# A change to a kernel

A Trainium2 kernel in raw Bass. Each change is traced through the code before it is run; then its result is given, and at the end why.

## The inputs

From the reference program:

~~~python
D_MODEL = 1024
BATCH = 1
SEQ = 512
DEPTH = 2
N_A_LAYERS = DEPTH // 2
N_B_LAYERS = DEPTH - N_A_LAYERS
D_SSM = D_MODEL
SSM_GROUP = 16
N_GROUPS = D_SSM // SSM_GROUP
STATE = 64
N_HEADS = 16
HEAD_DIM = 64
D_ATT = N_HEADS * HEAD_DIM
D_FF = 2816
CONV_W = 3
Q_BLOCK = 128
EPS = 1e-6
DT_MIN = 1e-3
DT_MAX = 1e-1
CTX_LEN = 256
GRID_W = 64
ROPE_BASE = 10000.0
GQA_HEADS = 8
GQA_KV_HEADS = 2
GQA_HEAD_DIM = 64
MLA_HEADS = 8
MLA_Q_RANK = 256
MLA_KV_RANK = 128
MLA_NOPE_DIM = 64
MLA_ROPE_DIM = 32
MLA_V_DIM = 64
ATTN_WIDTH = GQA_HEADS * GQA_HEAD_DIM + MLA_HEADS * MLA_V_DIM
ATTN_SPLITS = (GQA_HEADS * GQA_HEAD_DIM, GQA_KV_HEADS * GQA_HEAD_DIM, GQA_KV_HEADS * GQA_HEAD_DIM,
               MLA_Q_RANK, MLA_KV_RANK, MLA_ROPE_DIM, ATTN_WIDTH)
ATTN_IN = (GQA_HEADS + 2 * GQA_KV_HEADS) * GQA_HEAD_DIM + MLA_Q_RANK + MLA_KV_RANK + MLA_ROPE_DIM + ATTN_WIDTH
HY_WIDTH = D_MODEL
HY_ORDER = 2
HY_SHORT = 3
HY_BANDS = 16
HY_EMB = 1 + 2 * HY_BANDS
HY_FFN = 64
def setup_inputs(seed=0):
    out = dict(first_inputs(seed))
    for name, value in second_inputs(seed + 1).items():
        if name != "x":
            out[name + "_2"] = value
    return out
def setup_inputs(seed=0):
    import zlib
    import numpy as np
    out = dict(_drawn_inputs(seed))
    spreads = {}
    factors = {'norm_mix': 5.403,
     'norm_ffn': 2.794,
     'norm_kv': 5.363,
     'norm_final': 2.871,
     'ssm_a_re': 8.0,
     'ssm_b_re': 3.208,
     'ssm_b_im': 3.172,
     'ssm_c_re': 3.218,
     'ssm_c_im': 3.164,
     'ffn_conv_b': 8.0,
     'ctx_2': 3.129,
     'ada_b_2': 4.483,
     'norm_w_2': 4.952,
     'attn_q_norm_2': 8.0,
     'attn_k_norm_2': 8.0,
     'mla_q_norm_2': 8.0,
     'mla_kv_norm_2': 8.0,
     'hy_conv_b_2': 21.495,
     'hy_ffn_b1_2': 4.393,
     'hy_ffn_b2_2': 3.472,
     'hy_freq_2': 8.0}
    for name, (base, spread) in spreads.items():
        noise = np.random.default_rng([zlib.crc32(name.encode()), seed]).standard_normal(out[name].shape)
        drawn = base * np.exp(spread * noise) if base else spread * noise
        out[name] = __import__('jax').numpy.asarray(drawn.astype(out[name].dtype))
    for name, factor in factors.items():
        out[name] = (out[name] * factor).astype(out[name].dtype)
    return out
~~~

## The kernel

This version passes the check below. Parts that the changes do not touch are left out, as marked.

~~~python
from contextlib import ExitStack
import numpy as np
import concourse.bass as bass
from concourse import mybir
ALU = mybir.AluOpType
ACT = mybir.ActivationFunctionType
AX = mybir.AxisListType
F32 = mybir.dt.float32
F32R = mybir.dt.float32r
P = 128
D = 1024
KT = D // P
# ... lines 13 to 24 left out
PANEL = 8 * 256
SLOTS = 4
# ... lines 27 to 38 left out
for _name, _w in (("mix0", 8), ("mix1", 8), ("ffn0", 8), ("ffn1", 8), ("kv", 8), ("final", 8), ("nw0", 8),
# ... lines 40 to 44 left out
NCOLS = _n
MATS = {n: i for i, n in enumerate(("ident", "ones", "negtri", "negones", "blk", "rope", "later"))}
def build(nc, A, out):
    ctx = ExitStack()
    with ctx:
# ... lines 50 to 53 left out
        X = sb("X", KT * L)[:, :].rearrange("p (k t) -> p k t", k=KT)
        mats = sb("mats", len(MATS) * P)
        cols = sb("cols", NCOLS)
# ... lines 57 to 62 left out
        with nc.sbuf_tensor("Hb", [P, KT * L], F32) as Hb, nc.sbuf_tensor("ring", [P, SLOTS * PANEL], F32) as ring, \
                nc.sbuf_tensor("big", [P, BIG], F32) as big:
            pass
        with nc.sbuf_tensor("h_hi", [P, KT * L], F32R) as h_hi, nc.sbuf_tensor("raw", [P, 4 * HALF], F32) as raw, \
                nc.sbuf_tensor("h_lo", [P, KT * L], F32R) as h_lo, nc.sbuf_tensor("f_hi", [P, FT * L], F32R) as f_hi, \
                nc.sbuf_tensor("f_lo", [P, FT * L], F32R) as f_lo, nc.sbuf_tensor("w_hi", [P, 2 * HALF], F32R) as w_hi, \
                nc.sbuf_tensor("w_lo", [P, 2 * HALF], F32R) as w_lo, \
                nc.sbuf_tensor("ffn_buf", [P, BIG - 2 * FT * L - 4 * HALF], F32) as ffn_buf:
            pass
        with nc.sbuf_tensor("fore", [P, KT * L + SLOTS * PANEL + 26624], F32), \
                nc.sbuf_tensor("tail", [P, BIG - 26624], F32R) as tail:
            pass
        ctx.enter_context(nc.sbuf_tensor("rest", [P, KT * L + SLOTS * PANEL + BIG], F32))
        H = Hb[:, :].rearrange("p (k t) -> p k t", k=KT)
# ... lines 77 to 80 left out
        def col(n, i=0, r=P):
            return cols[0:r, COLS[n] + i:COLS[n] + i + 1]
        bank_full = [sem(f"bank_full{b}") for b in range(8)]
        bank_free = [sem(f"bank_free{b}") for b in range(8)]
        slot_full = [sem(f"slot_full{s}") for s in range(SLOTS)]
        raw_full = [sem(f"raw_full{s}") for s in range(4)]
        S = {n: sem(n) for n in (
            "consts_in", "x_in0", "x_in1", "x_in2", "x_in3", "ssm_in", "sq_ready", "sq_used", "h_ready", "x_ready",
            "dve_step", "act_step", "pool_step", "ssm_par_act", "ba_ready", "pw_ready", "hid_one", "d_in", "ada_in0",
            "ada_in1", "w_hi", "w_lo", "w_read", "h_raw", "yt_hi", "h_hi", "h_lo", "gate_hi", "ada_step",
            "ada_sums", "masks_ready", "ca_ready", "bbz_ready", "x_states", "k_diag", "t_zero", "t_in0", "t_in_pool0", "t_in1", "t_in_pool1", "t_in2", "t_in_pool2", "t_in3", "t_in_pool3",
            "conv_base", "silu_ready", "ln_ready", "sp_raw", "cum_done", "s_lat",
            "rn_ready", "ctx_ready", "lat_scaled", "x_normed", "sq_sum",
            "ks_hi", "ks_both", "qs_hi", "qs_both", "qs_last",
            "q_split", "k_split", "q_both0", "q_both1", "q_both2", "q_both3", "k_both",
            "w3_in", "conv_done", "lo_done", "k_rest", "q_low",
            "v_read",
# ... lines 98 to 104 stand in the diff
        freed, filled, last_release, tile = [0] * 8, [0] * 8, [None] * 8, {}
        turn = [0]
        def take(pe, key, bank=None, n=1, release=None):
            if bank is None:
                bank = turn[0] % 8
                turn[0] += 1
            for r in {last_release[b] for b in range(bank, bank + n)} - {None}:
                pe.wait_ge(*r)
            filled[bank] += 1
            if release is None:
                freed[bank] += 1
                release = (bank_free[bank], freed[bank])
            for b in range(bank, bank + n):
                last_release[b] = release
            assert key not in tile, key
            tile[key] = (bank, filled[bank], release)
            return psum[:, bank:bank + n, :] if n > 1 else psum[:, bank, :]
# ... lines 122 to 124 left out
        def full(key):
            return bank_full[tile[key][0]], tile[key][1]
        def free(key):
            return tile[key][2]
        def fills(ins, key):
            ins.then_inc(bank_full[tile[key][0]], 1)
# ... lines 131 to 133 left out
        loads, occupant, loaded, ring_turn = [], [[] for _ in range(SLOTS)], [0] * SLOTS, [0]
        def panel(pe, src, kts, width=256):
            s = ring_turn[0] % slots_used[0]
            ring_turn[0] += 1
            loads.append([src, ring[:, s * PANEL:s * PANEL + kts * width], slot_full[s], occupant[s]])
            loaded[s] += 16
            pe.wait_ge(slot_full[s], loaded[s])
            return s, ring[:, s * PANEL:s * PANEL + kts * width].rearrange("p (k n) -> p k n", k=kts)
        def panel_done(s, after):
            occupant[s] = [after]
# ... lines 144 to 155 left out
        def half_panel(pe, src, kts):
            n = len(half_read)
            half_width.append(kts * P)
            after = raw_after[n % 4] if n - half_first[0] < 4 else [(S["w_lo"], n - 3)]
            loads.append([src, raw[:, (n % 4) * HALF:(n % 4) * HALF + kts * P], raw_full[n % 4], after])
# ... lines 161 to 167 left out
        def leave_halves(h_read):
# ... lines 169 to 171 left out
            ring_turn[0] = 0
# ... lines 173 to 199 left out
        AP = ring[:, 3 * PANEL:3 * PANEL + 2048].rearrange("p (a j r g) -> p a j r g", a=2, j=SIZE, r=2)
# ... lines 201 to 203 left out
        BBZ = ring[:, 2 * PANEL:3 * PANEL].rearrange("p (r g h) -> p r g h", r=2, g=GH)
# ... lines 205 to 221 left out
        SM = small[:, :].rearrange("p (a g) -> p a g", g=32)
# ... lines 223 to 274 left out
        WT = [Hb[:, 0:ZW], Hb[:, ZW:2 * ZW], Hb[:, 2 * ZW:3 * ZW], ring[:, 2 * PANEL:2 * PANEL + ZW]]
# ... lines 276 to 334 left out
        def norm_src(name):
# ... lines 336 to 349 left out
            return [X[:, k, :] for k in range(KT)], L, "ones", D
        R_RELEASE = {"final": ("x_normed", 8), "nw0": ("lat_scaled", 8), "ctx": ("ctx_ready", 8),
                     "final2": ("out_done", 8)}
        WIDE_NORMS = ("mix0", "ffn0", "kv", "ffn1", "ctx", "nw0", "nw1", "final2")
        SUMMED = {"ffn0": 8, "kv": 16, "ffn1": 24, "nw0": 40, "nw1": 58, "final2": 66}
        def sq_of(name, k):
            if name in ("mix0", "ffn0", "ffn1"):
# ... lines 357 to 384 left out
        def _(pe):
            n_sq = [0]
            nh = [0]
            def keep_clock(n, bank=None):
                b = turn[0] % 8 if bank is None else bank
# ... lines 390 to 393 left out
            def sum_product(o, w, v, first, last):
                for j in range(4):
                    i = pe.matmul(o[32 * j:32 * j + 32, 0:P], w, v[:, j * P:(j + 1) * P], start=first, stop=last,
                                  skip_group_check=True)
                return i
            def sums_before(name):
                o = take(pe, ("norm", name))
# ... lines 401 to 405 left out
            def sums_last(name):
# ... lines 407 to 409 left out
                fills(sum_product(ps(("norm", name)), w, sq_of(name, KT - 1), False, True), ("norm", name))
            def factor(name):
                def mid(t):
# ... lines 413 to 415 left out
                    if t == 1:
                        if name == "kv":
                            o = take(pe, ("rc", name))
                            pe.wait_ge(S["rn_ready"], WIDE_NORMS.index(name) + 1)
                            fills(pe.transpose(o[:, 0:P], rows_of(name), mat("ident")), ("rc", name))
                        spread(name)
                return mid
            def norm(name):
                src, n, m, _ = norm_src(name)
                o = take(pe, ("norm", name))
                for k in range(len(src)):
                    pe.wait_ge(S["sq_ready"], n_sq[0] + 1)
                    n_sq[0] += 1
                    if name in WIDE_NORMS:
                        for j in range(n // P):
                            i = pe.matmul(o[32 * j:32 * j + 32, 0:P], mat("ones")[:, 0:32],
                                          sq_of(name, k)[:, j * P:(j + 1) * P], start=k == 0, stop=k == len(src) - 1, skip_group_check=True)
                    else:
                        i = pe.matmul(o[:, 0:n], mat(m), sq[:, (k % 4) * L:(k % 4) * L + n], start=k == 0,
                                      stop=k == len(src) - 1)
                    if k < len(src) - 1 and name != "ctx":
                        i.then_inc(S["sq_used"], 1)
                fills(i, ("norm", name))
                if name in WIDE_NORMS and name not in ("mix0", "ctx", "nw1"):
                    spread(name)
            def spread(name):
                key, r, n = ("rb", name), R_RELEASE.get(name), norm_src(name)[1]
                keep_clock(3 if name == "final2" else 0)
                o = take(pe, key, release=r and (S[r[0]], r[1]))
# ... lines 445 to 449 left out
                fills(i, key)
            def x_release(base, m):
                return None if base is None else (S["x_ready"], base + m + 1)
            def lin(name, w, nb, src, kts=KT, wait=None, n=L, ms=2, x_base=None, beside=None):
                for p_ in range(nb):
                    s, wp = panel(pe, w[p_][:, :], kts)
                    for m in range(ms):
                        key = (name, ms * p_ + m)
                        o = take(pe, key, release=x_release(x_base, ms * p_ + m))
                        for k in range(kts):
                            if wait and p_ == 0 and m == 0:
                                wait(k)
                            i = pe.matmul(o[:, 0:n], wp[:, k, m * P:(m + 1) * P], src(k), start=k == 0,
                                          stop=k == kts - 1)
                        fills(i, key)
                        if beside:
                            beside(ms * p_ + m)
# ... lines 467 to 488 stand in the diff
                        fills(pe.transpose(o[:, 0:P], rows_of("mix0"), mat("ident")), ("rb", "mix0"))
                panel_done(s, full(key))
            nh[0] += 8
            for t in range(8):
                key = ("U", t)
                if t == 0:
                    for nb in range(4):
                        for jt in range(2):
                            pe.wait_ge(*free(("u", nb, jt)))
                o = take(pe, key, bank=t % 4)
# ... lines 499 to 503 left out
                fills(i, key)
            for t in range(16):
# ... lines 506 to 508 left out
                o = take(pe, key)
# ... lines 510 to 512 left out
                fills(i, key)
            for t in range(8):
                key = ("V", t)
                o = take(pe, key)
# ... lines 517 to 528 left out
                fills(i, key)
            for t in range(8):
                key = ("K", t)
                o = take(pe, key)
# ... lines 533 to 539 left out
                fills(i, key)
            tiles = [take(pe, ("Y", t)) for t in range(8)]
            for q in range(2):
                for gh in range(2):
                    pe.wait_ge(S[f"t_in{2 * q + gh}"], 64)
                    pe.wait_ge(S[f"t_in_pool{2 * q + gh}"], 64)
                    for t in range(4 * q, 4 * q + 4):
                        for g_ in range(4):
                            pe.matmul(tiles[t][gh * 64:gh * 64 + 64, g_ * P:(g_ + 1) * P], U[:, gh * GH + 4 * t + g_, :],
                                      T[:, gh, q, :, 4 * (t % 4) + g_, :], start=g_ == 0, stop=False, skip_group_check=True)
            pe.wait_ge(S["x_states"], 1)
            for t in range(8):
                for g_ in range(4):
                    gi = 4 * t + g_
                    for gh in range(2):
                        h0 = gh * 64
                        for r, ca in enumerate((CAR, CAI)):
                            i = pe.matmul(tiles[t][h0:h0 + 64, g_ * P:(g_ + 1) * P], XST[h0:h0 + 64, 0:64, r, gi],
                                          ca[h0:h0 + 64, gi, 1:9, :].rearrange("p j h -> p (j h)"),
                                          start=False, stop=r == 1, skip_group_check=True)
                fills(i, ("Y", t))
            for m in range(8):
                key = ("YT", m)
                h0, ci = (m // 4) * 64, m % 4
                o = take(pe, key)
# ... lines 565 to 570 left out
                fills(i, key)
            def lin_split(key_of, w, tiles, hi_wait, lo_wait, beside=None, x_base=None, h=(HHI, HLO), mid=None, row_last=False):
                h_of, l_of = [(lambda k, v=v: v[k] if isinstance(v, list) else v[:, k, :]) for v in h]
                for t in range(tiles):
                    key = key_of(t)
                    o = take(pe, key, release=x_release(x_base, t))
# ... lines 577 to 588 left out
                    fills(i, key)
                    half_read.append(full(key))
# ... lines 591 to 599 left out
            lags_at.append(len(loads) + 4)
            lin_split(lambda t: ("glu", t), A["ssm_w_glu"], 16, lambda k: pe.wait_ge(S["yt_hi"], k + 1),
                      lambda k: pe.wait_ge(*free(("YT", k))))
            def ada_turn(j):
                key = ("ada", j)
                o = take(pe, key)
# ... lines 606 to 608 left out
                fills(i, key)
            def ffn(l):
# ... lines 611 to 613 left out
                lin_split(lambda t: (f"up{l}", t), A[f"ffn_w_up{l}"], 2 * FT, h_hi_wait(f"ffn{l}"), h_lo_wait(f"ffn{l}"), beside,
                          h=H_PARTS[f"ffn{l}"], mid=factor(f"ffn{l}"), row_last=True)
                for m in range(KT):
                    key = (f"down{l}", m)
                    o = take(pe, key, release=x_release(8 + 16 * l, m))
                    for kc in range(3):
                        kn = min(KT, FT - KT * kc)
                        hi, lo = half_panel(pe, A[f"ffn_w_down{l}"][m][:, kc * HALF:kc * HALF + kn * P], kn)
# ... lines 622 to 628 left out
                        if kc < 2:
                            i.then_inc(S["w_read"], 1)
                            half_read.append((S["w_read"], 16 * l + 2 * m + kc + 1))
                        else:
                            fills(i, key)
                            half_read.append(full(key))
                    for j in ADA_DOWN[m - 1] if l == 0 and m else ():
                        ada_turn(j)
                    if m == 3 and l:
                        norm("ctx")
# ... lines 639 to 641 left out
            lin_split(lambda t: ("k", t), A["kv_k"], 8, h_hi_wait("kv"), h_lo_wait("kv"), h=H_PARTS["kv"],
                      mid=factor("kv"), row_last=True, beside=lambda t: ada_turn(ADA_UP + 7) if t == 1 else None)
            for c in range(2):
                tiles = [take(pe, ("v", c, t)) for t in range(4)]
                for q in range(4):
                    hi, lo = half_panel(pe, A["kv_v"][4 * c + q][:, :], KT)
                    hi, lo = (w.rearrange("p k n -> p (k n)").rearrange("p (k n) -> p k n", k=2) for w in (hi, lo))
                    for t in range(4):
# ... lines 650 to 654 left out
                        if q == 3:
                            fills(i, ("v", c, t))
                    if q < 3:
                        i.then_inc(S["v_read"], 1)
                        half_read.append((S["v_read"], 3 * c + q + 1))
                    else:
                        half_read.append(full(("v", c, 3)))
            lin_split(lambda t: ("q", t), A["attn_w_q"], 8, h_hi_wait("mix1"), h_lo_wait("mix1"),
# ... lines 663 to 665 left out
            def scores(h):
# ... lines 667 to 677 left out
                for i in (1, 3, 2, 0):
                    if i == 1:
                        take(pe, ("zA", h), bank=3 * (h % 2) + 1, n=2)
                    if i == 0:
                        take(pe, ("zB", h), bank=3 * (h % 2))
                    pe.matmul(zblk(o, i), KS[:, h, i * P:(i + 1) * P], Q_TWICE[h][:, i * P:L], start=i != 3, stop=False,
                              skip_group_check=True)
                    pe.matmul(zblk(o, i), K_ALONE[h % 2][i], Q_LOW[h // 2][:, i * P:L], start=False, stop=False,
                              skip_group_check=True)
                    m = pe.matmul(zblk(o, i)[:, 0:P], masks[:, 0, :], masks[:, 1, :], start=False, stop=False,
                                  skip_group_check=True)
                    if i == 2:
                        fills(m, ("zA", h))
                fills(m, ("zB", h))
            def cumulate(h):
# ... lines 693 to 696 left out
                def tri(i, sp):
                    return pe.matmul(zblk(o, i), NEGTRI, sp[:, ZAT[i]:ZAT[i] + L - P * i], start=False, stop=True,
                                     skip_group_check=True)
                def later(i, sp):
                    for j in range(i + 1, 4):
                        m = pe.matmul(zblk(o, i, P * (j - i)), NEGONES, sp[:, ZAT[j]:ZAT[j] + L - P * j], start=False,
                                      stop=True, skip_group_check=True)
# ... lines 704 to 715 left out
                m = pe.matmul(zblk(o, 0), NEGTRI, SPL[:, 0:L], start=False, stop=True, skip_group_check=True)
                m.then_inc(S["cum_done"], 1)
            def values(t, late):
# ... lines 719 to 723 left out
                o = ps(key) if late else take(pe, key, bank=6 + t % 2)
# ... lines 725 to 728 left out
                for i in (1, 2, 3) if late else (0,):
                    for h in (2 * t, 2 * t + 1):
                        r = 64 * (h % 2)
                        m = pe.matmul(o[r:r + 64, i * P:L], VT[:, i, h * HD:(h + 1) * HD],
                                      WT[h % 4][:, ZAT[i]:ZAT[i] + L - P * i], start=i == 0, stop=i == 3,
                                      skip_group_check=True)
                if late:
                    fills(m, key)
# ... lines 737 to 745 left out
            lin_split(lambda t: ("wo", t), A["attn_w_o"], 8, o_wait, o_wait, x_base=16, h=(LATE_HI, LATE_LO))
# ... lines 747 to 749 left out
            ring_turn[0] = 2
            kv_s, kvp = panel(pe, A["in_kv"][0][:, :], KT)
            ckv_s, ckvp = panel(pe, A["in_ckv"][0][:, :], KT, width=192)
            lat = lambda k: HA[:, k, LC:LA]
            ctx_k = lambda k: XC[:, k, :]
            def keys(what, seg, src, n):
                wp, c0, c1, r0 = {"ka": (kvp, 0, P, 0), "ckv": (ckvp, 0, P, 0), "kpe": (ckvp, P, 192, 64)}[what]
                o = take(pe, (what, seg))
                for k in range(KT):
                    i = pe.matmul(o[r0:r0 + c1 - c0, 0:n], wp[:, k, c0:c1], src(k), start=k == 0, stop=k == KT - 1)
                fills(i, (what, seg))
            def token_values(seg, src, n):
                o = take(pe, ("va", seg))
# ... lines 763 to 766 left out
                fills(i, ("va", seg))
# ... lines 768 to 779 left out
            norm(SMALL_NORMS[0])
            token_values(1, lat, L)
            norm(SMALL_NORMS[1])
            panel_done(kv_s, full(("va", 1)))
            lat_hi, lat_lo = (lambda k: pe.wait_ge(S["lat_hi"], k + 1)), (lambda k: pe.wait_ge(S["lat_lo"], k + 1))
            lin_split(lambda t: ("cq", t), A["in_cq"], 2, lat_hi, lat_lo, beside=lambda m: norm(SMALL_NORMS[2]) if m else None,
# ... lines 786 to 788 left out
            norm(SMALL_NORMS[3])
            keys("kpe", 1, lat, L)
            panel_done(ckv_s, full(("kpe", 1)))
            lin_split(lambda t: ("qa", t), A["in_q"], 4, lat_hi, lat_lo,
                      beside=lambda m: norm(SMALL_NORMS[4 + m // 2]) if m % 2 == 0 else None, h=(LAT_HI, LAT_LO))
            lin_split(lambda t: ("gate", t), A["in_gate"], 8, lat_hi, lat_lo,
                      beside=lambda m: norm(SMALL_NORMS[6 + m]) if m < 3 else None, h=(LAT_HI, LAT_LO))
# ... lines 796 to 798 left out
            for t in (4, 0, 1, 2, 3):
                key = ("rot", t)
                o = take(pe, key, bank=t)
                fills(pe.matmul(o, mat("rope"), QA[:, t, :] if t < 4 else KA2[:, LC:LA], start=True, stop=True), key)
            s, wp = panel(pe, A["mla_w_uq"][0][:, :], 2, width=1024)
            def queries(key, c, bank):
                o = take(pe, key, bank=bank)
                for k in range(2):
                    i = pe.matmul(o, wp[:, k, c * P:(c + 1) * P], CQ[:, k, :], start=k == 0, stop=k == 1)
                fills(i, key)
            for t in range(4):
                queries(("qm", t), t, bank=(5, 6, 7, 0)[t])
            for g in range(2):
                queries(("qpe", g), 4 + g, bank=(5, 7)[g])
                queries(("qturn", g), 6 + g, bank=(6, 4)[g])
            panel_done(s, full(("qturn", 1)))
            s, wp = panel(pe, A["mla_w_ukv"][0][:, :], 1, width=1024)
            for t in range(4):
                for seg, (a, b) in enumerate(((0, LC), (LC, LA))):
                    key = ("km", t, seg)
                    o = take(pe, key, bank=seg + 2 * (t % 2))
                    fills(pe.matmul(o[:, 0:b - a], wp[:, 0, t * P:(t + 1) * P], CKV[:, a:b], start=True, stop=True), key)
            for t in range(6):
                key = ("vm", t)
                o = take(pe, key, bank=t % 4)
                fills(pe.matmul(o, CKV[:, t * P:(t + 1) * P], wp[:, 0, 512:1024], start=True, stop=True), key)
            panel_done(s, full(key))
            def sm_scores(n):
                h, qt = sm_head(n)
                key = ("s", n)
                o = take(pe, key, bank=2 * (n % 2), n=2)
# ... lines 830 to 835 left out
                if n == 32:
                    pe.wait_ge(S["q_pe_in"], 128)
# ... lines 838 to 841 left out
                    pe.wait_ge(S["km_ready"], 8)
# ... lines 843 to 850 left out
                fills(i, key)
            def sm_turn(n):
                for c in range(2):
                    key = ("pt", n, c)
                    o = take(pe, key, bank=4 + c)
# ... lines 856 to 860 left out
                    fills(i, key)
            def sm_values(p_):
                t, q = p_ // 4, p_ % 2
                key = ("o2", p_ // 2)
                if q == 0:
                    take(pe, key, bank=6 + (p_ // 2) % 2)
# ... lines 867 to 874 left out
                for m in range(6):
                    for a in range(2):
                        h = 2 * t + a
                        v = VA[:, m, a * 64:a * 64 + 64] if h < 8 else VM[:, m, (h - 8) * 64:(h - 7) * 64]
                        pe.matmul(o[64 * a:64 * a + 64, q * P:(q + 1) * P], v, PT[(2 * p_ + a) % 4][:, m, :],
                                  start=m == 0, stop=m == 5, skip_group_check=True)
                for a in range(2):
                    pe.wait_ge(S["diag"], 2 * p_ + a + 1)
                    i = pe.matmul(o[64 * a:64 * a + 64, (2 + q) * P:(3 + q) * P], mat("ones")[:, 0:64],
                                  DIAG[:, (2 * p_ + a) % 8, :], start=True, stop=True, skip_group_check=True)
                if q:
                    fills(i, key)
# ... lines 887 to 895 left out
            def hidden(m):
# ... lines 897 to 899 left out
                o = take(pe, ("hid", i_))
                pe.wait_ge(*((S["hid_ready"], 1) if i_ else (S["hid_in"], 32)))
                w, h = (small[0:64, 64:128], HID[0][0:64, :]) if i_ else (small[0:33, 0:64], EMB[0:33, :])
                fills(pe.matmul(o[0:64, :], w, h, start=True, stop=True), ("hid", i_))
            enter_halves([full(("s", 39))])
            lin_split(lambda t: ("wo2", t), A["attn_w_out"], 8, lambda k: pe.wait_ge(S["g_hi"], k + 1),
                      lambda k: pe.wait_ge(S["g_lo"], k + 1), beside=hidden, x_base=32, h=H_PARTS["wo2"])
            leave_halves(full(("wo2", 7)))
            pe.wait_ge(S["hid_ready"], 2)
# ... lines 909 to 911 left out
            def filter_norm(u):
                key = ("nrm", u)
                o = take(pe, key)
                pe.wait_ge(S["abs_sum"], u + 1)
                for c in range(4):
                    i = pe.matmul(o[:, c:c + 1], FSUM[u % 2][:, c * P:(c + 1) * P], mat("ones")[:, 0:1], start=True, stop=True)
                fills(i, key)
            def filters(u):
                for d, t in FILTERS:
                    key = ("f", u, d, t)
                    o = take(pe, key)
# ... lines 923 to 926 left out
                    fills(i, key)
# ... lines 928 to 933 left out
            for u in range(4):
                if u < 3:
                    filters(u + 1)
                for f in range(2):
                    for a, (tab, par) in enumerate(((FWDC, 0), (FWDC, 1), (FWDS, 0), (FWDS, 1))):
                        key = ("fs", u, f, a)
                        o = take(pe, key)
# ... lines 941 to 945 left out
                        fills(i, key)
                if u < 3:
                    filter_norm(u)
            def z_turn(o_, hf):
                for t in range(4):
                    key = ("zt", o_, hf, t)
                    o = take(pe, key)
# ... lines 953 to 958 left out
                    fills(i, key)
            def z_spectrum(o_, hf, f):
                u = 4 * o_ + 2 * hf + f
                for a, (tab, par) in enumerate(((FWDC, 0), (FWDC, 1), (FWDS, 0), (FWDS, 1))):
                    key = ("sp", u, a)
                    o = take(pe, key)
# ... lines 965 to 969 left out
                    fills(i, key)
            def z_back(o_, hf):
                keys = [("y", o_, 4 * hf + c) for c in range(4)]
                for f in range(2):
                    for c in range(4):
                        if f == 0:
                            take(pe, keys[c])
# ... lines 977 to 979 left out
                        for par in range(2):
                            for q, tab in enumerate((INVC, INVS)):
                                i = pe.matmul(o[:, par * 256:par * 256 + 256], YW[:, f, 2 * q + par, c * P:(c + 1) * P],
                                              tab[:, f, par * 256:par * 256 + 256], start=f == 0 and q == 0 and par == 0,
                                              stop=f == 1 and q == 1, skip_group_check=True)
                        if f:
                            fills(i, keys[c])
            def convolve(t):
                if t == 1:
                    filter_norm(3)
                if t in SPEC_LOAD_AT:
                    u = SPEC_LOAD_AT[t]
                    loads.append([spec[u // 4, (u // 2) % 2, u % 2], SPEC, S["spec_in"],
# ... lines 993 to 1001 left out
            spectra_at.append(len(loads) + 4)
            lin_split(lambda t: (f"z{t // 8}" if t < 24 else "zg", t % 8), A["hy_in"], 32, h_hi_wait("nw1"), h_lo_wait("nw1"),
                      beside=convolve)
            lin_split(lambda t: ("wo3", t), A["hy_w_out"], 8, lambda k: pe.wait_ge(S["z_hi"], k + 1),
                      lambda k: pe.wait_ge(S["z_lo"], k + 1), x_base=40, h=H_PARTS["wo3"], row_last=True)
            sums_before("final2")
            keep_clock(2)
            sums_last("final2")
            spread("final2")
        @block.sync
        def _(sp):
# ... lines 1013 to 1025 stand in the diff
                if n == lags_at[0]:
                    sp.wait_ge(S["t_zero"], 1)
                    for q in range(2):
                        sp.wait_ge(S["k_diag"], 2 + q)
                        for hf in range(2):
                            for j in range(0, CH, 2):
                                put(T[16 * j:16 * j + 16, hf, q, j:CH, :, :], KA[16 * hf:16 * hf + 16, q, 0:CH - j, :, :],
                                    f"t_in{2 * q + hf}")
                if n == spectra_at[0]:
                    for u in range(8):
                        sp.wait_ge(S["spec_used"], u + 1)
                        put(spec[u // 4, (u // 2) % 2, u % 2], SPO[:, :], "spec_out")
# ... lines 1038 to 1040 left out
            for i in range(4):
                sp.wait_ge(S["out_done"], 2 * i + 2)
                put(out[:, 2 * i:2 * i + 2, :], X[:, 2 * i:2 * i + 2, :], "result_out")
            sp.wait_ge(S["result_out"], 64)
        @block.scalar
        def _(act):
# ... lines 1047 to 1053 left out
            def norm(name, ready=None, then=None, mid=None):
                src, n, _, d = norm_src(name)
                if name in WIDE_NORMS:
                    act.preload_act_table_set("sqrt_and_others")
                if name in WIDE_NORMS[2:]:
                    act.wait_ge(*full(("rb", WIDE_NORMS[WIDE_NORMS.index(name) - 2])))
                for k, s in enumerate(src):
                    if ready:
                        ready(k)
                    if k >= 4:
                        act.wait_ge(S["sq_used"], n_used[0] + k - 3)
                    act.activation(sq[:, (k % 4) * L:(k % 4) * L + n], s, ACT.Square).then_inc(S["sq_ready"], 1)
                n_used[0] += len(src) - 1
                if then is not None:
                    split_hi(then)
                if mid is not None:
                    split_hi(mid)
                act.wait_ge(*full(("norm", name)))
                if name in WIDE_NORMS:
                    dst = rows_of(name)
                    o = ps(("norm", name))[0:n // 4, 0:P]
                else:
                    dst, o = rms[:, 0:n], ps(("norm", name))[:, 0:n]
                frees(act.activation(dst, o, ACT.Sqrt, bias=eps[0:o.shape[0], :], scale=1.0 / d), ("norm", name))
                if then is not None:
                    split_hi(then + 1)
# ... lines 1080 to 1097 left out
            def gained(name, k):
                act.activation(H_PARTS[name][0][:, k, :], X[:, k, :], ACT.Copy, scale=col(name, k)).then_inc(S["h_hi"], 1)
            def row(name, k):
# ... lines 1101 to 1105 left out
                act.activation(sq_of(name, k), X[:, k, :], ACT.Square).then_inc(S["sq_ready"], 1)
            def root(name):
                if name not in ("nw0", "nw1", "final2"):
                    act.preload_act_table_set("sqrt_and_others")
                act.wait_ge(*full(("norm", name)))
                frees(act.activation(rows_of(name), ps(("norm", name))[:, 0:P], ACT.Sqrt,
                                     bias=col("eps") if name == "nw0" else eps, scale=1.0 / D), ("norm", name))
# ... lines 1113 to 1117 left out
            def context_root():
                act.wait_ge(*full(("norm", "ctx")))
                frees(act.activation(rows_of("ctx"), ps(("norm", "ctx"))[0:LC // 4, 0:P], ACT.Sqrt,
                                     bias=eps[0:LC // 4, :], scale=1.0 / D), ("norm", "ctx"))
            act.wait_ge(S["ssm_in"], 16)
            act.activation(SM[:, 3, :], SM[:, 2, :], ACT.Exp).then_inc(S["ssm_par_act"], 1)
            def square_mix0(k):
                act.wait_ge(S[f"x_in{k // 2}"], 16)
                act.activation(sq_of("mix0", k).rearrange("p (t m) -> p m t", t=4),
                               X[:, k, :].rearrange("p (m t) -> p m t", t=4), ACT.Square).then_inc(S["sq_ready"], 1)
# ... lines 1128 to 1137 left out
            act.wait_ge(*full(("norm", "mix0")))
            frees(act.activation(rows_of("mix0"), ps(("norm", "mix0"))[:, 0:P], ACT.Sqrt, bias=eps, scale=1.0 / D),
                  ("norm", "mix0"))
            act.wait_ge(S["cols_in"], 16)
            act.activation(small[:, 616:632], cols[:, COLS["c"]:COLS["c"] + 16], ACT.Silu).then_inc(S["s_lat"], 1)
            for nb in range(4):
                for jt in range(2):
                    key = ("u", nb, jt)
                    act.wait_ge(*full(key))
                    if nb == 0 and jt == 0:
                        act.wait_ge(*free(("rb", "mix0")))
                    for jj in range(2):
                        v = ps(key)[:, jj * 256:jj * 256 + 256].rearrange("p (g h) -> p g h", g=16)
                        i = act.activation(UTM[:, 16 * nb:16 * nb + 16, 2 * jt + jj, :], v, ACT.Copy,
                                           scale=R4[:, 2 * jt + jj:2 * jt + jj + 1])
                        if jj:
# ... lines 1154 to 1330 left out
            def small_root(i):
# ... lines 1332 to 1335 left out
                act.wait_ge(*full(("norm", name)))
                frees(act.activation(rms[:, 0:n], ps(("norm", name))[:, 0:n], ACT.Sqrt, bias=eps, scale=1.0 / d),
                      ("norm", name))
# ... lines 1339 to 1381 left out
            def sm_exp(n):
                act.wait_ge(S["neg_max"], n + 1)
# ... lines 1384 to 1394 left out
            def gated_hi(t):
                act.wait_ge(*free(("o2", 2 * t + 1)))
                if t == 0:
                    act.wait_ge(S["km_ready"], 8)
                    act.wait_ge(S["q_split"], 16)
                    act.wait_ge(S["q_pe_in"], 128)
# ... lines 1401 to 1411 left out
            def hidden(i):
                act.wait_ge(S["arg_ready"], 2 + i)
                act.activation(HID[i][0:64, :], ARG[0:64, :], ACT.Sin).then_inc(S["hid_ready"], 1)
# ... lines 1415 to 1421 left out
            act.wait_ge(S["hid_ready"], 2)
# ... lines 1423 to 1431 left out
            for u in range(4):
# ... lines 1433 to 1435 left out
                for t in range(4):
                    n = 4 * u + t
                    for d in range(2):
                        act.wait_ge(*free(("f", u, d, t)))
                        if n >= 2:
                            act.wait_ge(*((S["larger"], n - 1) if d else (S["abs_used"], n - 1)))
                        act.activation((FAB, ODD_ABS)[d][t % 2], FE[u % 2][:, d, t, :], ACT.Abs).then_inc(S["absr"], 1)
# ... lines 1443 to 1500 left out
        def _(pool):
# ... lines 1502 to 1522 left out
            for hf in range(2):
                pool.dma_start(scr[16 * hf:16 * hf + 16, 0:GH], A["ssm_d"][:, hf * GH:(hf + 1) * GH]).then_inc(S["d_in"], 16)
# ... lines 1525 to 1551 left out
            def ada_load(j):
# ... lines 1553 to 1556 left out
                pool.dma_start(ada_weights(j), A[f"ada_w{j // 24}"][j % 24][:, :].rearrange("p (k n) -> p k n", k=KT)) \
# ... lines 1558 to 1604 left out
            for n in range(HALVES):
# ... lines 1606 to 1608 left out
                if n == 2 * FT + 5:
                    pool.wait_ge(*full(("up1", 2 * FT - 1)))
                    pool.dma_start(XC[:, :, :], A["ctx"][:, :, :]).then_inc(S["ctx_in"], 16)
            pool.wait_ge(S["x_ready"], 32)
            pool.wait_ge(*full(("norm", "nw0")))
            pool.dma_start(ROPE[:, :, :], A["rope"][:, :, :]).then_inc(S["rope_in"], 16)
# ... lines 1615 to 1629 left out
            for h in range(8):
                pool.tensor_copy(KM[64:96, h, :], KPE[64:96, :]).then_inc(S["km_ready"], 1)
            for g in range(2):
                pool.wait_ge(S["roped"], g + 1)
                for j in range(4):
                    pool.dma_start(QM[64:96, 4 * g + j, :], QPE[g][32 * j:32 * j + 32, :]).then_inc(S["q_pe_in"], 16)
            pool.dma_start(small[0:64, 0:128], A["hy_w12"][:, :]).then_inc(S["hid_in"], 16)
            pool.dma_start(EMB[0:33, :], A["emb"][:, :]).then_inc(S["hid_in"], 16)
# ... lines 1638 to 1642 left out
            pool.dma_start(W3[0:65, :], A["hy_w3"][:, :]).then_inc(S["w3_in"], 16)
            pool.dma_start(DEC[:, :, :], A["decay"][:, :, :]).then_inc(S["dec_in"], 16)
# ... lines 1645 to 1648 left out
            pool.dma_start(DFT[:, :], A["dft"][:, :]).then_inc(S["dft_in"], 16)
            for u in range(4):
# ... lines 1651 to 1655 left out
                for t in range(4):
# ... lines 1657 to 1659 left out
                    else:
                        pool.wait_ge(S["abs_used"], 4 * u + t)
                        i = pool.tensor_tensor(FSUM[u % 2], FSUM[u % 2], FAB[t % 2], ALU.add)
                    i.then_inc(S["abs_used"], 1)
                pool.wait_ge(S["abs_used"], 4 * u + 4)
                pool.sem_inc(S["abs_sum"], 1)
# ... lines 1666 to 1668 left out
        def _(dve):
# ... lines 1670 to 1676 left out
            def inv_rms(name):
                _, n, _, _ = norm_src(name)
                dve.wait_ge(*free(("norm", name)))
# ... lines 1680 to 1688 left out
            def norm(name, gain, dst, shift=None, sig="h_ready"):
                src, n, _, _ = norm_src(name)
                r = inv_rms(name)
                for k, s in enumerate(src):
                    if shift is None:
                        STT(dst(k), s, gain(k), r, ALU.mult, ALU.mult).then_inc(S[sig], 1)
                    else:
                        step(STT(dst(k), s, gain(k), r, ALU.mult, ALU.mult))
                        if k:
                            dve.wait_ge(S["dve_step"], steps[0] - 1)
                            TS(dst(k - 1), dst(k - 1), shift(k - 1), None, ALU.add).then_inc(S[sig], 1)
                if shift is not None:
                    own()
                    TS(dst(k), dst(k), shift(k), None, ALU.add).then_inc(S[sig], 1)
# ... lines 1703 to 1710 left out
            for q in range(2):
# ... lines 1712 to 1718 left out
                step(STT(rq, kq, -PI_HI, th, ALU.mult, ALU.add))
                own()
                step(STT(rq, kq, -PI_MID, rq, ALU.mult, ALU.add))
                own()
                step(STT(rq, kq, -PI_LO, rq, ALU.mult, ALU.add))
                own()
                if q:
                    step(TS(rq, rq, float(np.pi / 2), None, ALU.add))
                    own()
                i = TS(rq, rq, PI_SAFE, -PI_SAFE, ALU.min, ALU.max)
# ... lines 1729 to 1735 stand in the diff
                   col("mix0", k), None, ALU.mult).then_inc(S["h_ready"], 1)
            dve.wait_ge(S["ssm_par_act"], 3)
            step(dve.memset(PW[:, 0, 0, :], 1.0))
            step(dve.memset(PW[:, 1, 0, :], 0.0))
            step(TT(PW[:, 0, 1, :], mag, cs, ALU.mult))
            step(TT(PW[:, 1, 1, :], mag, sn, ALU.mult))
            own()
            def bc(v, a):
                return v.rearrange("p (a g) -> p a g", a=1).broadcast_to([P, a, 32])
            t1, t2 = PTMP[:, 0, :, :], PTMP[:, 1, :, :]
# ... lines 1746 to 1757 left out
            fr, fi, den, am1, ta, tb = (SM[:, 13 + q, :] for q in range(6))
# ... lines 1759 to 1768 left out
            step(TT(tb, am1, aim, ALU.mult))
            own()
            step(TT(fr, fr, ta, ALU.add))
            step(TT(fi, fi, tb, ALU.subtract))
# ... lines 1773 to 1787 left out
            dve.wait_ge(*free(("norm", "mix0")))
            dve.reciprocal(rows_of("mix0"), rows_of("mix0")).then_inc(S["rn_ready"], 1)
# ... lines 1790 to 1793 left out
            own()
            step(dve.tensor_copy(BB_PS[:, :, :, :], BB[:, :, :, :]))
            own()
            dve.wait_ge(*full(("rb", "mix0")))
            frees(dve.tensor_copy(R4, ps(("rb", "mix0"))[:, 0:P:32]), ("rb", "mix0"))
            step(TS(BB[:, 1, :, :], BB[:, 1, :, :], -1.0, None, ALU.mult))
            BAv = BA[:, :, :, :].rearrange("p r g (j h) -> p r g j h", j=CH)
            for j in range(CH):
                cmul((BAv[:, 0, :, j, :], BAv[:, 1, :, j, :]), BB_PS[:, 0, :, :], BB_PS[:, 1, :, :], PW[:, 0, 7 - j, :],
                     PW[:, 1, 7 - j, :], BTMP[:, 0, :, :], BTMP[:, 1, :, :])
# ... lines 1804 to 1809 stand in the diff
            dve.memset(ring[:, 2 * PANEL:3 * PANEL], 0.0).then_inc(S["bbz_ready"], 1)
            dve.wait_ge(S["bbz_ready"], 1)
            for hf in range(2):
                rr = slice(64 * hf, 64 * hf + 64)
                dve.tensor_copy(BBZ[rr, :, :, 16 * hf:16 * hf + 16].rearrange("p r g h -> p (r g) h"),
                                BB[rr, :, :, :].rearrange("p r g h -> p (r g) h")).then_inc(S["bbz_ready"], 1)
            for r_ in range(2):
                step(dve.tensor_copy(AP[:, r_, 0, 0, :], PW[:, r_, 8, :]))
            own()
            for w in (1, 2, 4, 8):
# ... lines 1820 to 1900 left out
            def rest(name, k):
                hi, lo = H_PARTS[name]
                dve.wait_ge(S["h_hi"], SPLIT_AT[name] + k + 1)
                STT(lo[:, k, :], X[:, k, :], col(name, k), hi[:, k, :].bitcast(F32), ALU.mult, ALU.subtract) \
                    .then_inc(S["h_lo"], 1)
            for m in range(8):
# ... lines 1907 to 1912 left out
                TT(X[:, m, :], X[:, m, :], t, ALU.add).then_inc(S["x_ready"], 1)
# ... lines 1914 to 1918 left out
            def add_x(name, gatecol=None, beside=None, factor=None, then=None, squares=None):
                for m in range(8):
# ... lines 1921 to 1926 left out
                    if factor:
# ... lines 1928 to 1931 left out
                        i = TT(X[:, m, :], DOWN_R, X[:, m, :], ALU.add)
                    elif gatecol is None:
                        i = TT(X[:, m, :], ps(key), X[:, m, :], ALU.add)
                    else:
                        i = STT(X[:, m, :], ps(key), gatecol(m), X[:, m, :], ALU.mult, ALU.add)
# ... lines 1937 to 1965 left out
            def ada_reduce(j):
# ... lines 1967 to 1969 left out
                frees(dve.tensor_reduce(av, ps(key)[:, 0:nv * P].rearrange("p (v n) -> p v n", v=nv), AX.X, ALU.add), key)
            def ada_finish():
                for j in range(48):
                    dve.wait_ge(*free(("ada", j)))
                for l in range(2):
                    n = 2 - l
                    av = ada[:, 48 * l:48 * l + 48].rearrange("p (m c) -> p m c", c=2)
                    bv = cols[:, COLS[f"adab{l}"]:COLS[f"adab{l}"] + 24].rearrange("p (m a) -> p m a", a=1) \
                        .broadcast_to([P, 24, n])
                    nv = cols[:, COLS[f"nw{l}"]:COLS[f"nw{l}"] + 8].rearrange("p (m a) -> p m a", a=1) \
# ... lines 1980 to 1986 left out
                fv = cols[:, COLS["final"]:COLS["final"] + 8]
# ... lines 1988 to 1998 left out
            def norm_split(name, gain, shift, ks, r):
# ... lines 2000 to 2003 left out
                for k in ks:
# ... lines 2005 to 2007 left out
                    step(STT(v, X[:, k, :], gain(k), r, ALU.mult, ALU.mult))
# ... lines 2009 to 2019 left out
            def ffn(l):
# ... lines 2021 to 2058 left out
                def finish(m):
# ... lines 2060 to 2063 left out
                    if m == 5:
                        dve.wait_ge(*free(("norm", "ctx")))
# ... lines 2066 to 2146 left out
            dve.wait_ge(*free(("norm", "nw0")))
            dve.reciprocal(rows_of("nw0"), rows_of("nw0")).then_inc(S["rn_ready"], 1)
            dve.wait_ge(*full(("rb", "nw0")))
            for k in range(KT):
                STT(HA[:, k, LC:LA], X[:, k, :], adac(0, 1, k), ps(("rb", "nw0")), ALU.mult, ALU.mult) \
# ... lines 2152 to 2167 left out
            dve.wait_ge(S["rope_in"], 16)
# ... lines 2169 to 2186 left out
            def rope_queries(g):
# ... lines 2188 to 2194 left out
                TT(QPE[g], QPE[g], turned, ALU.add).then_inc(S["roped"], 1)
# ... lines 2196 to 2202 left out
            def sm_max(n):
# ... lines 2204 to 2209 left out
                TS(small[:, 576 + n % 4:577 + n % 4], mx, -sm_scale(n), None, ALU.mult).then_inc(S["neg_max"], 1)
# ... lines 2211 to 2269 left out
            def hidden(m):
# ... lines 2271 to 2279 left out
                if m == 7:
                    dve.memset(EMB[0:65, 0:2 * P], 0.0).then_inc(S["first_ready"], 1)
                    dve.wait_ge(S["first_ready"], 1)
                    dve.wait_ge(S["hid_ready"], 2)
# ... lines 2284 to 2289 left out
            dve.wait_ge(S["dec_in"], 16)
# ... lines 2291 to 2301 left out
            def decay(u):
                def largest(t):
                    n = 4 * u + t
                    dve.wait_ge(S["absr"], 2 * n + 2)
                    TT(FAB[t % 2], FAB[t % 2], ODD_ABS[t % 2], ALU.max).then_inc(S["larger"], 1)
                if u >= 2:
                    dve.wait_ge(*full(("fs", u - 2, 1, 3)))
                    dve.wait_ge(S["absr"], 8 * (u - 1))
                for d, t in FILTERS:
# ... lines 2311 to 2313 left out
                    if (u, d, t) == (0, 1, 0):
                        dve.wait_ge(*free(("norm", "nw1")))
# ... lines 2316 to 2575 left out
~~~

## The check

Each version is built for the chip and then run in the instruction-level simulator with its race detector on. The run must end, and the outputs must be finite and agree with the reference within bounds. A version can fail by a data race, a semaphore race, a deadlock, NaN or inf, wrong values, a read of memory that it has not written, or a refusal by the build. The simulator fills memory that was never written with NaN and refuses most reads of bytes that still belong to an earlier tile.

## Change 1, to the kernel above

~~~diff
--- before.py
+++ after.py
@@ -98,7 +98,7 @@
             "neg_ready", "lat_hi", "lat_lo", "g_hi", "g_lo", "z_hi", "z_lo", "sp_hi", "sp_lo", "k_zeroed", "k_alone0", "k_alone1",
             "cols_in", "bc_in",
             "diag", "o2_part",
-            "rope_in", "roped", "q_pe_in", "km_ready", "neg_max", "hid_in", "hid_ready", "dec_in", "absr", "abs_used", "abs_sum",
+            "rope_in", "roped", "mix0_in", "q_pe_in", "km_ready", "neg_max", "hid_in", "hid_ready", "dec_in", "absr", "abs_used", "abs_sum",
             "evod", "spec_out", "spec_in", "spec_read", "spec_used", "yw", "cs_ready",
             "zs_ready", "z_ready", "gate2", "out_done", "ctx_in", "dft_in", "result_out", "kpe_ready", "qkv_ready",
             "arg_ready", "w3_mixed", "first_ready", "larger")}
@@ -467,22 +467,38 @@
                     panel_done(s, full(key))
             def h_wait(k):
                 pe.wait_ge(S["h_ready"], nh[0] + k + 1)
-            for nb in range(4):
+            halves_in = [ring[:, 4 * 256 * i:4 * 256 * (i + 1)] for i in range(2)]
+            for i in range(2):
+                loads.append([A["ssm_w_in"][0][:, 4 * 256 * i:4 * 256 * (i + 1)], halves_in[i], slot_full[0], []])
+            loaded[0] += 32
+            ring_turn[0] += 1
+            first = [take(pe, ("u", 0, jt), bank=2 + jt) for jt in range(2)]
+            for i in range(2):
+                pe.wait_ge(slot_full[0], 16 * (i + 1))
+                wp = halves_in[i].rearrange("p (k n) -> p k n", k=4)
+                for q in range(2):
+                    for tb in range(4):
+                        for k in (4 * i + 2 * q, 4 * i + 2 * q + 1):
+                            if tb == 0:
+                                h_wait(k)
+                            m = pe.matmul(first[tb // 2][:, (tb % 2) * 256:(tb % 2) * 256 + 256], H[:, k, tb * P:(tb + 1) * P],
+                                          wp[:, k % 4, :], start=k == 0, stop=k == KT - 1, skip_group_check=True)
+                        if k == KT - 1 and tb % 2:
+                            fills(m, ("u", 0, tb // 2))
+            panel_done(0, full(("u", 0, 1)))
+            pe.wait_ge(S["consts_in"], 16)
+            norm("mix0")
+            for nb in range(1, 4):
                 s, wp = panel(pe, A["ssm_w_in"][nb][:, :], KT)
                 for jt in range(2):
                     key = ("u", nb, jt)
                     o = take(pe, key, bank=(2 + 2 * nb + jt) % 4)
                     for jj in range(2):
                         for k in range(KT):
-                            if nb == 0 and jt == 0 and jj == 0:
-                                h_wait(k)
                             t0 = (2 * jt + jj) * P
                             i = pe.matmul(o[:, jj * 256:jj * 256 + 256], H[:, k, t0:t0 + P], wp[:, k, :],
                                           start=k == 0, stop=k == KT - 1)
                     fills(i, key)
-                    if nb == 0 and jt == 0:
-                        pe.wait_ge(S["consts_in"], 16)
-                        norm("mix0")
                     if (nb, jt) == (1, 0):
                         o = take(pe, ("rb", "mix0"), bank=1)
                         pe.wait_ge(S["rn_ready"], 1)
@@ -1013,13 +1029,15 @@
             def put(dst, src, s):
                 sp.dma_start(dst, src).then_inc(S[s], 16)
             put(SM[:, 0:3, :], A["ssm_a"][:, :, :], "ssm_in")
-            put(cols[:, :], A["cols"][:, :], "cols_in")
-            for i in range(2):
-                put(X[:, 2 * i:2 * i + 2, :], A["x"][:, 2 * i:2 * i + 2, :], f"x_in{i}")
+            put(cols[:, 0:KT], A["cols"][:, 0:KT], "mix0_in")
+            put(X[:, 0:2, :], A["x"][:, 0:2, :], "x_in0")
             for n, (src, dst, landed, after) in enumerate(loads):
                 if n == 1:
+                    put(X[:, 2:4, :], A["x"][:, 2:4, :], "x_in1")
+                if n == 2:
                     for i in range(2, 4):
                         put(X[:, 2 * i:2 * i + 2, :], A["x"][:, 2 * i:2 * i + 2, :], f"x_in{i}")
+                    put(cols[:, KT:NCOLS], A["cols"][:, KT:NCOLS], "cols_in")
                     put(BRAW[:, :, :, :], A["ssm_b"][:, :, :, :], "bc_in")
                     put(CC[:, :, :, :], A["ssm_c"][:, :, :, :], "bc_in")
                     put(mats[:, :], A["mats"][:, :], "consts_in")
@@ -1729,7 +1747,7 @@
                 step(i)
             own()
             dve.sem_inc(S["arg_ready"], 1)
-            dve.wait_ge(S["cols_in"], 16)
+            dve.wait_ge(S["mix0_in"], 16)
             for k in range(KT):
                 dve.wait_ge(S[f"x_in{k // 2}"], 16)
                 TS(H[:, k, :].rearrange("p (t m) -> p t m", t=4), X[:, k, :].rearrange("p (m t) -> p t m", t=4),
@@ -1804,6 +1822,7 @@
                 own()
             dve.sem_inc(S["ba_ready"], 1)
             dve.wait_ge(S["consts_in"], 16)
+            dve.wait_ge(S["cols_in"], 16)
             dve.tensor_copy(masks[:, 0, :], mat("ident")).then_inc(S["masks_ready"], 1)
             dve.tensor_copy(masks[:, 1, :], mat("later")).then_inc(S["masks_ready"], 1)
             dve.wait_ge(*full(("u", 3, 1)))
~~~

### Trace

1. Hunks in order.
 - Semaphore list: adds `mix0_in`.
 - PE block: panel 0 of `ssm_w_in` becomes two loads into `ring[:, 0:1024]` and `ring[:, 1024:2048]`, both on `slot_full[0]`. Keys `("u",0,0)` and `("u",0,1)` take banks 2 and 3, with k taken in pairs and each pair run over the four token blocks `tb`. `norm("mix0")` and the `consts_in` wait move behind both tiles, and the `nb` loop starts at 1.
 - Sync block: `cols` is split at column `KT` = 8, X chunk 1 goes out at n == 1, and chunks 2 and 3 with the rest of `cols` at n == 2.
 - DVE: the H loop waits on `mix0_in`, and a `cols_in` wait is added before `masks`.

2. Is the new name written before its wait? `put(cols[:, 0:KT], A["cols"][:, 0:KT], "mix0_in")` gives 16 and DVE waits for 16. The H loop reads `col("mix0", k)`. `mix0` is the first name in the printed table with width 8, so it takes columns 0..7 provided the counter starts at 0; that line is left out. The later `cols` reader on ACT printed here still has `act.wait_ge(S["cols_in"], 16)`, and DVE gets its own wait before `masks`. `cols_in` is still raised once, to 16. Unseen readers between the two DVE places cannot be judged.

3. Does the sync order hang? The issue order is ssm_a, cols 0..7, X0, load 0, X1, load 1, then at n == 2 X2, X3, the other cols, BRAW, CC and mats, then load 2. Loads 0 and 1 have `after` = `[]`. PE needs h_ready 1..8, hence X0..X3, all issued without any wait on PE. `consts_in` is issued before load 2, and PE waits for it after both u tiles. Nothing circular appears.

4. Slot bookkeeping. `ring_turn` becomes 1, so panels 1, 2 and 3 use slots 1, 2 and 3. `loaded[0]` is 32, and the next use of slot 0 waits for 48, after `panel_done(0, full(("u", 0, 1)))`. The halves hold 4*256 = 1024 columns each, 2048 in all = `PANEL`. Half 0 carries k 0..3 and half 1 k 4..7, and `wp[:, k % 4, :]` matches. Layout and bounds hold.

5. Banks. The old formula gave (2+0)%4 = 2 and 3 for nb = 0, and the new `bank=2 + jt` gives the same. `norm("mix0")` takes its bank from `turn`, which the explicit banks do not advance. ACT waits for `full(("norm", "mix0"))` before `full(("u", 0, 0))`. PE issues the norm after both u tiles without needing ACT to free them, so ACT still gets there. `("u",1,0)` takes bank 0 and waits for whatever last held it. No cycle is found.

6. Can `slot_full[0] >= 16` be met by the wrong increments? Sync runs load 0, then X1, then load 1, with no wait between, because both `after` lists are empty. Both target `slot_full[0]`, each adding 16. The first PE wait is `pe.wait_ge(slot_full[0], 16 * (i + 1))` with i = 0, that is 16, while the eventual total is 32. The Trainium skill's page "DMA: Bandwidth & Descriptors" says that completion is not first-in first-out even on one issuing engine. It adds that two DMAs in flight on one semaphore let an intermediate threshold fill from the later one's early engine completions. Here 10 increments of load 0 with 6 of load 1 already satisfy 16 while part of half 0 is missing. X1 in between raises another semaphore and orders nothing. The h_wait on X chunks comes after this wait and concerns other bytes.
   Before the change each slot had one load outstanding: `panel` appends one load whose `after` holds the previous reader. So a wait that different increments can meet is new here. The second wait, at 32, is sound, since it is the total. This is a fault in the program's structure and does not depend on luck with timing.

7. Do the PSUM groups survive the new loop order? For i = 0, q = 0:
 - tb = 0: k = 0 starts columns 0..255 of bank 2, then k = 1 adds.
 - tb = 1: k = 0 starts columns 256..511 of the same bank 2, `start=k == 0`, with 128 output partitions, so all four quadrants.
 - tb = 2 and 3 do the same in bank 3.

   Next, q = 1, tb = 0, k = 2 has start False. The Trainium skill's page "PSUM — Partial Sum Buffer" says that a first matmul clears the written-bits of the whole 2 KiB bank over the quadrants it writes, and that a matmul without it overwrites where the bit is clear. So the tb = 1 start cleared the bits of tb = 0's columns, and k = 2 overwrites the sum of k = 0 and 1. From k = 3 on it accumulates. Block tb = 1 keeps all eight terms; tb = 0 and tb = 2 each end with six of eight. The removed loop ran all k of jj = 0 before jj = 1 started, so a finished sum lost only its bits. `skip_group_check=True` silences the group check and mends nothing. ACT then copies both halves of each tile into `UTM`, so token blocks 0 and 2 carry finite wrong values into the scan.

8. Remaining places. `fills(m, ...)` fires at k = 7 with tb = 1 and tb = 3, each the last matmul into its bank. PE matmuls complete in program order, so each bank's increment covers all its writes. `h_wait(k)` is called only at tb = 0, and k = 0..7 each come up once there, before the other blocks use that k. `nh[0]` is 0 at that point and `norm` does not alter it. All operands are fp32 SBUF slices with PSUM outputs 256 columns wide, legal for TensorE.

9. Weighing. Two faults stand. The shared `slot_full[0]` with an intermediate wait of 16 is met at PE's first wait in the new block, before any of its matmuls, and the race detector is on. The bank-wide clearing is also certain, but shows only when outputs are compared after the run ends. The semaphore fault should therefore be reported first; if the detector treats two DMAs of one queue as ordered, wrong values follow instead. The forecast is a failure, most likely a semaphore race.

Verdict before the run: it fails with a semaphore race (chance of passing: 3 in 100).

### Result

The version failed with a semaphore race.

~~~text
SemaphoreRace: PE (I-53) waits for semaphore $116 slot_full0 >= 16, which can be met by SP (I-10907) (incremented it to 16) and also by SP (I-10909) (incremented it to 32): on hardware the wait may pass after either.
~~~

## Trying a fix

Step 6 found it: `slot_full0 >= 16` on PE (I-53), with SP's I-10907 and I-10909 as the two half loads. Half 1 needs its own semaphore. Step 7's fault stands behind it: only the first matmul into each bank may start.

~~~diff
--- before.py
+++ after.py
@@ -99,5 +99,5 @@
             "cols_in", "bc_in",
             "diag", "o2_part",
-            "rope_in", "roped", "mix0_in", "q_pe_in", "km_ready", "neg_max", "hid_in", "hid_ready", "dec_in", "absr", "abs_used", "abs_sum",
+            "rope_in", "roped", "mix0_in", "u_half_in", "q_pe_in", "km_ready", "neg_max", "hid_in", "hid_ready", "dec_in", "absr", "abs_used", "abs_sum",
             "evod", "spec_out", "spec_in", "spec_read", "spec_used", "yw", "cs_ready",
             "zs_ready", "z_ready", "gate2", "out_done", "ctx_in", "dft_in", "result_out", "kpe_ready", "qkv_ready",
@@ -469,11 +469,12 @@
                 pe.wait_ge(S["h_ready"], nh[0] + k + 1)
             halves_in = [ring[:, 4 * 256 * i:4 * 256 * (i + 1)] for i in range(2)]
+            half_full = (slot_full[0], S["u_half_in"])
             for i in range(2):
-                loads.append([A["ssm_w_in"][0][:, 4 * 256 * i:4 * 256 * (i + 1)], halves_in[i], slot_full[0], []])
-            loaded[0] += 32
+                loads.append([A["ssm_w_in"][0][:, 4 * 256 * i:4 * 256 * (i + 1)], halves_in[i], half_full[i], []])
+            loaded[0] += 16
             ring_turn[0] += 1
             first = [take(pe, ("u", 0, jt), bank=2 + jt) for jt in range(2)]
             for i in range(2):
-                pe.wait_ge(slot_full[0], 16 * (i + 1))
+                pe.wait_ge(half_full[i], 16)
                 wp = halves_in[i].rearrange("p (k n) -> p k n", k=4)
                 for q in range(2):
@@ -483,5 +484,5 @@
                                 h_wait(k)
                             m = pe.matmul(first[tb // 2][:, (tb % 2) * 256:(tb % 2) * 256 + 256], H[:, k, tb * P:(tb + 1) * P],
-                                          wp[:, k % 4, :], start=k == 0, stop=k == KT - 1, skip_group_check=True)
+                                          wp[:, k % 4, :], start=k == 0 and tb % 2 == 0, stop=k == KT - 1, skip_group_check=True)
                         if k == KT - 1 and tb % 2:
                             fills(m, ("u", 0, tb // 2))
~~~

Each half now has one load and one wait for 16. The next load into slot 0's bytes waits for `("u", 0, 1)`, and the increment to 32 comes from a load that SP issues later still, so it follows PE's first wait. In banks 2 and 3 the even block clears the bits, and the odd block's k = 0 overwrites. New risks are one more semaphore in the total and a left-out reader of `cols` between the two DVE waits; both look smaller than the chance of a pass. Chance of passing: 85 in 100.

The patched version passed the check.

The run confirms that the five changed lines and the one added line pass together; it was not run on a chip. The patch cures the race: each half has its own semaphore, and half 1 may still be in flight while PE works on half 0, so the split is kept. The `start` hunk was not tested alone, so no run proves its fault. The sync line that issues an entry of `loads` is left out, but the counts 16 and 32 on `slot_full0`, and the single instruction number between the two, which fits X1, point to the half loads.

## Why change 1 failed

For a wait for at least a count, an increment that it did not count is safe if it is ordered after that wait, or after the increments counted. Half 1's had neither order, because both `after` lists are empty. A chip could then multiply stale ring bytes and give wrong values; that was not run. In the passing kernel, panel 0 was a single load with a single wait for its full 16.

The trace in hindsight. Step 6 decided it, and it holds.

Step 7's second fault stands by the code and the PSUM page. The message reports the race alone, so the run does not show this fault.

The result settles step 9's doubt whether the detector takes these two DMAs of one queue as ordered: it does not. The pass also fits step 2, which partly rested on left-out lines: the start of the column counter and unseen `cols` readers.

To carry over. For a wait for at least a count, check that every increment it does not count is ordered after that wait or after the increments it counts; splitting one load into pieces on one semaphore can break this. When the loop over k is moved outside blocks that share quadrants of a PSUM bank, also check that no matmul starts there while another block's sum is unfinished.
